# A change to a kernel

A Trainium2 kernel in Tile. Each change is traced through the code before it is run; then its result is given, and at the end why.

## The inputs

From the reference program:

~~~python
D_MODEL = 2048
BATCH = 1
SEQ = 512
DEPTH = 1
DEC_BATCH = 8
DEC_SEQ = 16
PAST_LEN = 256
CHUNK = 64
MIX_WIDTH = D_MODEL
CONV_WIDTH = MIX_WIDTH // 2
CONV_KERNEL = 31
CONV_STATE = CONV_KERNEL - 1
HG_WIDTH = MIX_WIDTH - CONV_WIDTH
HG_HEAD_DIM = 128
HG_HEADS = HG_WIDTH // HG_HEAD_DIM
HG_BLOCK = CHUNK // 4
D_FF = ((8 * D_MODEL + 767) // 768) * 256
IN_COLS = 2 * CONV_WIDTH + 4 * HG_WIDTH
SPLITS = [CONV_WIDTH, 2 * CONV_WIDTH, 2 * CONV_WIDTH + HG_WIDTH,
          2 * CONV_WIDTH + 2 * HG_WIDTH, 2 * CONV_WIDTH + 3 * HG_WIDTH]
ALPHA = (2.0 * DEPTH) ** 0.25
BETA = (8.0 * DEPTH) ** -0.25
LN_EPS = 1e-5
kernel_name = "hymba_conformer_hgrn2_stream_step"
_first_inputs = setup_inputs
_narrow_inputs = setup_inputs
~~~

The reference program's inputs, by name, type and shape:

~~~text
x_prompt: float32 [1, 512, 2048]
x_sample: float32 [8, 16, 2048]
cache_conv: float32 [1, 8, 30, 1024]
state_hgrn: float32 [1, 8, 8, 128, 128]
w_in: float32 [1, 2048, 6144]
b_in: float32 [1, 6144]
w_dw: float32 [1, 31, 1024]
b_dw: float32 [1, 1024]
conv_norm_g: float32 [1, 1024]
conv_norm_b: float32 [1, 1024]
hg_lower_bounds: float32 [2, 1024]
hg_norm_g: float32 [1, 128]
w_out: float32 [1, 2048, 2048]
ln1_g: float32 [1, 2048]
ln1_b: float32 [1, 2048]
w_gate: float32 [1, 2048, 5632]
w_up: float32 [1, 2048, 5632]
w_down: float32 [1, 5632, 2048]
ln2_g: float32 [1, 2048]
ln2_b: float32 [1, 2048]
~~~

## The kernel

This version passes the check below. Parts that the changes do not touch are left out, as marked.

~~~python
from collections import deque
from contextlib import ExitStack
import numpy as np
import concourse.bass as bass
import concourse.tile as tile
from concourse import mybir
from concourse._compat import with_exitstack
F32 = mybir.dt.float32
F32R = mybir.dt.float32r
U8 = mybir.dt.uint8
AF = mybir.ActivationFunctionType
ALU = mybir.AluOpType
AX = mybir.AxisListType
PSUM = bass.MemoryType.PSUM
P = 128
D = 2048
KD = D // P
NTOK = 640
TH = NTOK // 2
SEQ = 512
NB = 8
LB = 16
CW = 1024
CT = CW // P
TAPS = 31
HIST = TAPS - 1
HEADS = 8
DFF = 5632
FT = DFF // P
QUADS = FT // 2
PAIRS_OUT = KD // 2
DOWN = (1, 2, 6, 7, 4, 5, 3)
EARLY = 20
ALPHA = 2.0 ** 0.25
EPS = 1e-5
DEFER = 4
NORM_AT = 6
PRODUCTS = ((1, 2), (6, 7), (5, 3), (4,))
STORED = ((4,), (6, 7), (5, 3))
BUDGET = 2.5
PER_TRANSFER = 84
SHARE = 0.8
SPARE = 1.8
MIXERS = "c0 c1 h0 c2 h1 c3 c4 h2 c5 h3 c6 c7 h4 h5 h6 h7".split()
LEVELS = (2, 4, 8, 16, 32, 64)
C_BIN = 0
C_WDW = C_BIN + 48
C_BDW = C_WDW + CT * TAPS
C_CNG = C_BDW + CT
C_CNB = C_CNG + CT
C_LB = C_CNB + CT
C_NG = C_LB + 2 * HEADS
# ... lines 53 to 56 left out
NPAR = C_L2B + KD
M_ID = 0
M_ONES = M_ID + P
M_PAIRS = M_ONES + P
M_STREAM = M_PAIRS + P
NCON = M_STREAM + NB
@with_exitstack
def kernel_body(ctx, tc, xT, cacheT, s_in, w_in, w_out, w_last, w_gate, w_up, w_down,
# ... lines 65 to 67 left out
    cp = ctx.enter_context(tc.tile_pool(name="cp", bufs=1))
    wp = ctx.enter_context(tc.tile_pool(name="wp", bufs=3))
    xp = ctx.enter_context(tc.tile_pool(name="xp", bufs=1))
    tp = ctx.enter_context(tc.tile_pool(name="tp", bufs=4))
    sp = ctx.enter_context(tc.tile_pool(name="sp", bufs=2))
    dp = ctx.enter_context(tc.tile_pool(name="dp", bufs=1, space=bass.MemoryType.DRAM))
    pg = ctx.enter_context(tc.tile_pool(name="pg", bufs=2, space=PSUM))
    ph = ctx.enter_context(tc.tile_pool(name="ph", bufs=2, space=PSUM))
    def psg():
        return pg.tile([P, 2, 512], F32, tag="g", name="psg")
    def psd():
        return ph.tile([P, 2, 512], F32, tag="h", name="psd")
    def psh():
        return ph.tile([P, 1024], F32, tag="h", name="psh")
    def tmp(shape=(P, NTOK)):
        return tp.tile(list(shape), F32, tag="tmp", name="tmp")
    ctx.enter_context(tc.manual_schedule(engines={mybir.EngineType.PE, mybir.EngineType.DVE, mybir.EngineType.Activation}))
    mixer = ExitStack()
    hp = mixer.enter_context(tc.tile_pool(name="hp", bufs=1))
    par = cp.tile([P, NPAR], F32, name="par")
    con = cp.tile([P, NCON], F32, name="con")
    msk = cp.tile([P, len(LEVELS), P // 2], U8, name="msk")
    def col(i):
        return par[:, i:i + 1]
# ... lines 92 to 95 left out
    eps = cp.tile([P, 1], F32, name="eps")
    vec.memset(eps, EPS)
    warm = cp.tile([P, 1], F32, name="warm")
    def load_constants():
        nc.sync.dma_start(par, params)
        nc.sync.dma_start(con, consts)
        mraw = hp.tile([P, len(LEVELS), P // 2], F32, tag="s0", name="mraw")
        nc.sync.dma_start(mraw, masks)
        pool.tensor_copy(msk, mraw)
    lanes = []
    fillers = deque()
    credit = [0.0]
    def tick(budget=BUDGET):
        credit[0] = min(credit[0], 0.0) + budget
        for g in list(lanes):
            try:
                credit[0] -= next(g)
            except StopIteration:
                lanes.remove(g)
        for g in list(fillers):
            while credit[0] > 0:
                try:
                    cost = next(g)
                except StopIteration:
                    fillers.remove(g)
                    break
                if cost is None:
                    break
                credit[0] -= cost
    def fill():
        try:
            return next(fillers[0])
        except StopIteration:
            fillers.popleft()
            return 0.0
    def finish(g):
        for _ in g:
            pass
    def part(src, hi, lo, lows=None):
        act.copy(hi, src)
        low = lambda: vec.tensor_tensor(lo, src, hi.bitcast(F32), op=ALU.subtract)
        lows.append(low) if lows is not None else low()
    def columns(w, n=4):
        hi, lo = w
        return [(hi[:, P * q:P * (q + 1)], lo[:, P * q:P * (q + 1)]) for q in range(n)]
# ... lines 141 to 145 left out
    def take(ahead=None):
        if ahead is None:
            ahead = len(rings) - 1
        while (feed or sources) and len(ready) <= ahead:
            if not sources:
                sources.append(feed.popleft()())
            src = sources.popleft()
            n = src.shape[-1]
            hi, lo = (rings[0].tile([P, 512], F32R, tag=tag, name=tag, bufs=3 if rings[0] is wp else 1)[:, :n]
# ... lines 155 to 163 left out
    def settle():
        while lows:
            lows.popleft()()
    def feed_weights(*srcs, offset=2500):
        raws = []
        def width(src):
            return src.shape[-1] * (src.shape[1] if len(src.shape) == 3 else 1)
        def raw():
            if not raws:
                with tc.high_priority(offset=offset):
                    t = wp.tile([P, 1024], F32, tag="raw", name="raw")
# ... lines 175 to 187 left out
    def split(kt, half, src, lows=None):
        t = xp.tile([P, 2, TH], F32R, tag=f"x{kt}_{half}", name="x")
        part(src, t[:, 0], t[:, 1], lows)
        return t[:, 0], t[:, 1]
    background = deque()
    since = [0]
    def mac(out, w, x, start, stop):
        since[0] += 3 * len(x)
        if since[0] >= PER_TRANSFER and background:
            since[0] = 0
            background.popleft()()
        for ps, (xh, xl) in zip(out, x):
            pe.matmul(ps, w[0], xh, start=start, stop=False)
            pe.matmul(ps, w[0], xl, start=False, stop=False)
        for ps, (xh, xl) in zip(out, x):
            pe.matmul(ps, w[1], xh, start=False, stop=stop)
    def gemm(xs, out, done, each=None):
        for u in range(4):
            ws = take()
            for q in range(4):
                kt = 4 * u + q
                mac(out, ws[q], xs[kt], kt == 0, kt == KD - 1)
            tick()
            settle()
            if u == 3:
                credit[0] -= done() or 0.0
            if each:
                each(u)
    xs = {}
    def load_x(kt):
        t = tmp()
        with tc.high_priority(offset=5000):
            nc.sync.dma_start(t, xT[:, kt])
        xs[kt] = [split(kt, h, t[:, TH * h:TH * (h + 1)]) for h in range(2)]
    def first_pair(outs):
        load_x(0)
        for u in range(4):
            ws = []
            for i, out in enumerate(outs):
                ws.append(take(0 if u == 0 else 1 if u < 3 else None))
                if u == 0 and i == 0:
                    continue
                for kt in range(4 * u, 4 * u + 4):
                    if kt + 1 < KD and kt + 1 not in xs:
                        load_x(kt + 1)
                    for j in range(2) if u == 0 else (i,):
# ... lines 234 to 239 left out
    lbt = cp.tile([P, 5 * HEADS], F32, name="lbt")
    lm, e0, e1, lb, oml = (lbt[:, HEADS * i:HEADS * (i + 1)] for i in range(5))
    def lower_bounds():
        l0, l1 = par[:, C_LB:C_LB + HEADS], par[:, C_LB + HEADS:C_LB + 2 * HEADS]
        vec.tensor_tensor(lm, l0, l1, op=ALU.max)
        vec.tensor_tensor(e0, l0, lm, op=ALU.subtract)
        vec.tensor_tensor(e1, l1, lm, op=ALU.subtract)
        act.activation(e0, e0, AF.Exp)
        act.activation(e1, e1, AF.Exp)
        vec.tensor_tensor(e1, e0, e1, op=ALU.add)
        vec.reciprocal(e1, e1)
        vec.tensor_tensor(lb, e0, e1, op=ALU.mult)
        vec.tensor_scalar(oml, lb, -1.0, 1.0, op0=ALU.mult, op1=ALU.add)
    def log_rsqrt(dst, v):
        act.activation(dst, v, AF.Ln)
        yield 0.0
        act.activation(dst, dst, AF.Exp, scale=-0.5)
    def newton(dst, v, scr):
        vec.tensor_tensor(scr, dst, dst, op=ALU.mult)
        vec.scalar_tensor_tensor(scr, scr, -0.5, v, op0=ALU.mult, op1=ALU.mult)
        vec.scalar_tensor_tensor(dst, scr, 1.5, dst, op0=ALU.add, op1=ALU.mult)
    def both(ps):
        return ps[:, :, :TH]
    def by_half(t):
        return t.rearrange("p (h n) -> p h n", h=2)
    HALF = QUADS * P
    s_d = {i: [dp.tile([P, HALF], F32, name=f"s{i}_{p}") for p in range(PAIRS_OUT)] for i in (5, 7, 6, 3)}
    def quarter_of(p, r, c):
        return w_down[2 * p + r, :, HALF * c:HALF * (c + 1)]
    def weight_sums():
        for terms in (lambda p: [(5, quarter_of(p, 1, 0), quarter_of(p, 1, 1)),
                                 (7, quarter_of(p, 0, 0), quarter_of(p, 1, 0))],
                      lambda p: [(6, s_d[5][p], quarter_of(p, 0, 0))],
                      lambda p: [(3, s_d[6][p], quarter_of(p, 0, 1))]):
            for p in range(PAIRS_OUT):
                for i, *two in terms(p):
                    for j in range(2):
                        out, x, y = (t[:, HALF // 2 * j:HALF // 2 * (j + 1)] for t in (s_d[i][p], *two))
                        background.append(lambda out=out, x=x, y=y: (act.dma_start(out, x),
                                                                     pool.dma_start(out, y, accum_op=ALU.add)))
    mixed = {}
    def new_mixed(i):
        if i % 2 == 0:
            mixed[i // 2, "pair"] = xp.tile([P, 2, NTOK], F32, tag=f"mx{i // 2}", name="mx")
        mixed[i] = mixed[i // 2, "pair"][:, i % 2]
        return mixed[i]
    def conv_tile(c):
# ... lines 287 to 289 left out
        u = hp.tile([P, HIST + SEQ], F32, tag="u", name="u", bufs=2)
        us = hp.tile([P, NB, HIST + LB], F32, tag="us", name="us", bufs=2)
        pool.memset(u[:, :HIST], 0.0)
        hist = tmp((P, NB, HIST))
        pool.dma_start(hist, cacheT[c])
        pool.tensor_copy(us[:, :, :HIST], hist)
        def streams(ap):
            return ap.rearrange("p (b l) -> p b l", b=NB)
        def gate():
            act.activation(by_half(cv), both(pb), AF.Sigmoid, bias=col(C_BIN + CT + c))
        def glu():
            for out, a, g in ((u[:, HIST:HIST + TH], pa[:, 0, :TH], cv[:, :TH]),
                              (u[:, HIST + TH:], pa[:, 1, :SEQ - TH], cv[:, TH:SEQ]),
                              (us[:, :, HIST:], streams(pa[:, 1, SEQ - TH:TH]), streams(cv[:, SEQ:]))):
                vec.scalar_tensor_tensor(out, a, col(C_BIN + c), g, op0=ALU.add, op1=ALU.mult)
            st = tmp((P, HIST * (NB + 1)))
            pool.tensor_copy(st[:, :HIST], u[:, SEQ:])
            pool.tensor_copy(streams(st[:, HIST:]), us[:, :, LB:])
            pool.dma_start(conv_p[c], st[:, :HIST])
            pool.dma_start(conv_s[c], st[:, HIST:])
            fillers.append(conv_taps(c, u, us))
            return 1.0
        oa, ob = [pa[:, 0, :TH], pa[:, 1, :TH]], [pb[:, 0, :TH], pb[:, 1, :TH]]
# ... lines 313 to 334 left out
    csum = sp.tile([P, NTOK], F32, tag="sums", name="csum")
    def conv_sum(c):
        if c == 1:
            vec.tensor_tensor(csum, mixed[0], mixed[1], op=ALU.add)
        elif c > 1:
            vec.tensor_tensor(csum, csum, mixed[c], op=ALU.add)
    def mean_of(t, out, n):
        for i in range(0, n, TH):
            j = i // TH
            pe.matmul(out[:, 512 * j:512 * j + TH], ones, t[:, i:i + TH], start=True, stop=True)
    def conv_norm():
# ... lines 346 to 348 left out
        mv, *spare = [sp.tile([P, NTOK], F32, tag=tag, name="cn") for tag in ("xr", "xr", "sums")]
        act.activation(by_half(mv), by_half_ps(mean), AF.Copy, scale=float(D // CW))
        yield 0.0
        for c in range(CT + 2):
            if c < CT:
                vec.tensor_tensor(mixed[c], mixed[c], mv, op=ALU.subtract)
            if c == 2:
                vec.tensor_copy(csum, spare[0])
            elif c > 2:
                vec.tensor_tensor(csum, csum, spare[c % 2], op=ALU.add)
            if 0 < c <= CT:
# ... lines 360 to 362 left out
        mean_of(csum, var, NTOK)
        rs, (v, sc) = csum, spare
        act.activation(by_half(v), by_half_ps(var), AF.Identity, bias=eps, scale=float(D // CW))
        yield from log_rsqrt(rs, v)
        yield 0.0
        newton(rs, v, sc)
        yield 2.2
        for c in range(CT + 2):
            if c < CT:
                vec.tensor_tensor(mixed[c], mixed[c], rs, op=ALU.mult)
            if c > 1:
                vec.tensor_tensor(mixed[c - 2], mixed[c - 2], spare[c % 2], op=ALU.mult)
# ... lines 375 to 378 left out
    def by_half_ps(ps):
        return ps.rearrange("p (h n) -> p h n", h=2)[:, :, :TH]
    qm = hp.tile([P, NB, P], F32, name="qm")
    pool.memset(qm, 0.0)
    def silu_from(ps, dst, bias):
        sg = tmp()
        act.activation(by_half(sg), both(ps), AF.Sigmoid, bias=bias)
        vec.scalar_tensor_tensor(by_half(dst), both(ps), bias, by_half(sg), op0=ALU.add, op1=ALU.mult)
    def wide(tag):
        return sp.tile([P, NTOK], F32, tag=tag, name=tag, bufs=1)
    def blk(t, c):
        return t[:, P * c:P * (c + 1)]
    def chunks(t, n):
        return t[:, :P * n].rearrange("p (c t) -> p c t", t=P)
    def transposed(src, dst=None):
        ps = psh()
        for c in range(5):
            pe.transpose(blk(ps, c), blk(src, c), ident)
        if dst is not None:
            act.copy(dst, ps[:, :NTOK])
        return ps
    def head(h, each=None):
        nt = 2 * CT + h
        f, k, q, late = wide("a0"), wide("a1"), wide("a2"), {}
        def out():
            ps = psg()
            return ps, [ps[:, 0, :TH], ps[:, 1, :TH]]
        def forget():
            sf = tmp()
            act.activation(by_half(sf), both(pf), AF.Sigmoid, bias=col(C_BIN + nt + HEADS))
            vec.tensor_scalar(f, sf, oml[:, h:h + 1], lb[:, h:h + 1], op0=ALU.mult, op1=ALU.add)
            vec.tensor_scalar(k, f, -1.0, 1.0, op0=ALU.mult, op1=ALU.add)
            return 0.8
        def query():
            silu_from(pq, q, col(C_BIN + nt))
            lanes.append(recurrence(h, f, k, q, late))
            return 0.8
        def value():
            late["v"] = wide("a4")
            act.activation(by_half(late["v"]), both(pi), AF.Identity, bias=col(C_BIN + nt + 2 * HEADS))
        def output_gate():
            late["g"] = wide("a7")
            silu_from(pgt, late["g"], col(C_BIN + nt + 3 * HEADS))
            return 0.8
# ... lines 423 to 430 left out
    def recurrence(h, f, k, q, late):
        s0 = hp.tile([P, NB, P], F32, tag="s0", name="s0")
        pool.dma_start(s0, s_in[:, h].rearrange("b k v -> k b v"))
        a = wide("a3")
        def upper(t, c, m):
            return blk(t, c).rearrange("p (b two m) -> p b two m", two=2, m=m)[:, :, 1]
# ... lines 437 to 451 left out
        tt = hp.tile([P, NTOK], F32, tag="tt", name="tt")
# ... lines 453 to 457 left out
        yield 0.9
        vt, kt = wide("a6"), wide("a5")
        for i, m in enumerate(LEVELS):
            if m == 16:
# ... lines 462 to 488 left out
        for g in range(2):
            vm = tmp((P, 4, P))
            vec.tensor_tensor(vm, blk(vt, 4).unsqueeze(1).to_broadcast([P, 4, P]),
                               smask[:, 4 * g:4 * g + 4].unsqueeze(2).to_broadcast([P, 4, P]), op=ALU.mult)
# ... lines 493 to 498 left out
        st = hp.tile([P, 4, P], F32, tag="st", name="st")
# ... lines 500 to 517 left out
        pool.dma_start(hg_s[:, h].rearrange("b k v -> k b v"), s0)
        sq = tmp()
        act.activation(sq, po[:, :NTOK], AF.Square)
        yield -1.5
        sm = hp.tile([P, 3, 5], F32, tag="sm", name="sm", bufs=2)
        ms, rs, sc = sm[:, 0], sm[:, 1], sm[:, 2]
        vec.tensor_reduce(ms, chunks(sq, 5), AX.X, ALU.add)
        vec.tensor_scalar(ms, ms, 1.0 / P, EPS, op0=ALU.mult, op1=ALU.add)
        act.activation(rs, ms, AF.Sqrt)
        yield 0.8
        vec.reciprocal(rs, rs)
        newton(rs, ms, sc)
        on = tmp()
        vec.tensor_tensor(chunks(on, 5), chunks(po, 5), rs.unsqueeze(2).to_broadcast([P, 5, P]), op=ALU.mult)
        yield 1.2
        pt = transposed(on)
# ... lines 534 to 536 left out
    def stream_blocks(t):
        base = t[:, 0, :LB]
        return bass.AP(base.tensor, base.offset, [list(base.ap[0]), [P + LB, NB], [1, LB]])
    ms = {kt: [None, None] for kt in range(KD)}
    def split_mixed(kt, h):
        ms[kt][h] = split(kt, h, mixed[kt][:, TH * h:TH * (h + 1)])
    def split_early(u):
        for kt in range(4 * u, min(4 * u + 4, KD - 1)):
            split_mixed(kt, 0)
        if u == 0:
            raw = wp.tile([P, 1024], F32, tag="raw", name="raw")
            nc.sync.dma_start(raw[:, :DEFER * P], w_last)
            last_w.extend(hp.tile([P, HIST + SEQ], F32R, tag="u", name="wl", bufs=2) for _ in range(2))
            part(raw[:, :DEFER * P], *(t[:, :DEFER * P] for t in last_w))
    last_w = []
    def split_second():
        for kt in range(KD - 1):
            split_mixed(kt, 1)
            yield 0.8
# ... lines 556 to 559 left out
        tiles = (CT + i, i) if job[0] == "c" else [2 * CT + HEADS * g + i for g in (1, 0, 2, 3)]
# ... lines 561 to 563 left out
    for h in range(2):
        for n in range(KD):
            for u in range(2):
                feed_weights(w_out[n][:, u, :1024 - P * (u == 1 and h == 0 and n < DEFER)])
    products = [((w_gate, w_up)[i % 2][i // 2], i < EARLY) for i in range(2 * QUADS)]
    for wq, _ in products[:EARLY]:
# ... lines 570 to 573 left out
    for job in MIXERS[1:]:
        i = int(job[1])
        if job[0] == "h":
            if i == NORM_AT:
                while fillers:
                    fill()
                lanes.append(conv_norm())
            head(i, split_early if i == HEADS - 1 else None)
            continue
        while taps_done[0] < i - 1:
            fill()
        conv_tile(i)
    fillers.append(split_second())
    res = {}
    hs = {kt: [None, None] for kt in range(KD)}
    def half(t, h):
        return t[:, TH * h:TH * (h + 1)]
    def res_pair(p, h):
        return res[p][:, :, TH * h:TH * (h + 1)]
    def pair_tmp():
        return tmp((P, 2, TH))
    def accumulate(sums, t, first):
        if first:
            vec.tensor_copy(sums, t)
        else:
            vec.tensor_tensor(sums, sums, t, op=ALU.add)
    def project(h, sums):
# ... lines 601 to 603 left out
        for p in range(KD // 2):
            ps = psg()
            xr = sp.tile([P, 2, TH], F32, tag="xr", name="xr")
            pool.dma_start(xr, xT[:, 2 * p:2 * p + 2, TH * h:TH * (h + 1)])
            wait = h == 0 and 2 * p < DEFER
            for j in range(2):
                kt = 0
                while kt < KD - wait:
# ... lines 612 to 616 left out
                    settle()
            pend.append((p, ps, xr))
            if wait and 2 * p + 2 < DEFER:
                continue
            if wait:
                while lanes:
                    tick(SPARE)
                split_mixed(KD - 1, 0)
                split_mixed(KD - 1, 1)
                for p2, ps2, _ in pend:
                    for j in range(2):
                        mac([ps2[:, j, :TH]], wl[2 * p2 + j], [ms[KD - 1][h]], False, True)
                while fillers:
                    fill()
            for p2, ps2, xr2 in pend:
                if h == 0:
                    res[p2] = xp.tile([P, 2, NTOK], F32, tag=f"mx{p2}", name="res")
# ... lines 634 to 637 left out
    def mean_pair(sums, out):
        for j in range(2):
            pe.matmul(out, ones, sums[:, j], start=j == 0, stop=j == 1)
    def across(t):
        return t.unsqueeze(1).to_broadcast([P, 2, TH])
    h_d = [dp.tile([P, 2, NTOK], F32, name=f"h_d{p}") for p in range(KD // 2)]
    PAIRS = [0, 4, 1, 5, 2, 6, 3, 7]
    def norm1(h, sums):
# ... lines 646 to 664 left out
        t = pair_tmp()
        rs, (v, sc) = sums[:, 0], (t[:, 0], t[:, 1])
        act.activation(v, var[:, :TH], AF.Identity, bias=eps)
        yield from log_rsqrt(rs, v)
        yield 0.0
        newton(rs, v, sc)
        yield 1.2
        lows = deque()
        def run(n=4):
            n = min(n, len(lows))
            for _ in range(n):
                lows.popleft()()
            return 0.45 * n
        def affine(p):
            r = res_pair(p, h)
            for j in range(2):
                n = 2 * p + j
                act.activation(r[:, j], r[:, j], AF.Identity, bias=col(C_L1B + n), scale=col(C_L1G + n))
                if h == 0 or n >= KD // 2:
                    hs[n][h] = split(n, h, r[:, j], lows)
            if h == 1:
                pool.dma_start(h_d[p], res[p])
        if h == 0:
            for i, p in enumerate(PAIRS):
                r = res_pair(p, h)
                cost = 0.7 + run()
                vec.tensor_tensor(r, r, across(rs), op=ALU.mult)
                if i:
                    affine(PAIRS[i - 1])
                yield cost
            affine(p)
        else:
            for i in range(0, KD // 2, 2):
                for p in PAIRS[i:i + 2]:
                    r = res_pair(p, h)
                    vec.tensor_tensor(r, r, across(rs), op=ALU.mult)
                yield 1.5
                affine(PAIRS[i])
# ... lines 703 to 715 left out
    def pair_sums():
        return sp.tile([P, 2, TH], F32, tag="sums", name="sums")
    for h in range(2):
        sums = pair_sums()
        project(h, sums)
        lanes.append(norm1(h, sums))
    mixer.close()
    gp = ctx.enter_context(tc.tile_pool(name="gp", bufs=5))
    rings.append(gp)
    KH = KD // 2
    b11, b21 = [hs[k][0] for k in range(KH)], [hs[KH + k][0] for k in range(KH)]
    t1, t2, t3, t4 = [], [], [], []
    def combine(k):
        lower, upper = res[k // 2][:, k % 2], res[k // 2 + KH // 2][:, k % 2]
        h11, h12, h21, h22 = half(lower, 0), half(lower, 1), half(upper, 0), half(upper, 1)
        ta, tb = pair_tmp(), pair_tmp()
        vec.tensor_tensor(ta[:, 0], h12, h11, op=ALU.subtract)
        vec.tensor_tensor(ta[:, 1], h22, ta[:, 0], op=ALU.subtract)
        vec.tensor_tensor(tb[:, 0], h22, h12, op=ALU.subtract)
        vec.tensor_tensor(tb[:, 1], ta[:, 1], h21, op=ALU.subtract)
        return ta, tb
    def combined(k, ta, tb, lows):
        m = xp.tile([P, 2, 2, TH], F32R, tag=f"mx{k // 2 + KH // 2 * (k % 2)}", name="t12")
        part(ta, m[:, 0], m[:, 1], lows)
        t1.append((m[:, 0, 0], m[:, 1, 0]))
        t2.append((m[:, 0, 1], m[:, 1, 1]))
        m = sp.tile([P, 2, TH], F32R, tag=f"a{k}", name="t3", bufs=1)
        part(tb[:, 0], m[:, 0], m[:, 1], lows)
        t3.append((m[:, 0], m[:, 1]))
        t4.append(split(k, 1, tb[:, 1], lows))
    later = deque()
    def follow(budget=SHARE):
        spent = 0.0
        while later and spent < budget:
            cost, f = later.popleft()
            f()
            spent += cost
        return spent
    def product(out, x, s):
        for q, c in enumerate(take()):
            k = 4 * s + q
            mac([out], c, [x[k]], k == 0, k == KH - 1)
        settle()
        follow()
    def early(store):
        ps = psg()
        for s in range(2):
            product(ps[:, 0, :TH], b11, s)
            product(ps[:, 1, :TH], b21, s)
            if s == 0:
                tick()
        t = pair_sums()
        def first():
            act.copy(t[:, 0], ps[:, 0, :TH])
        def second():
            vec.tensor_tensor(t[:, 1], t[:, 0], ps[:, 1, :TH], op=ALU.add)
            pool.dma_start(store, t)
        later.extend([(SHARE, first), (0.4, second)])
        tick()
    def feed_quad(wq, stored):
        for s in range(2):
            a, mixes = {}, {}
            def mix(x, y, op):
                t = gp.tile([P, 512], F32, tag="S", name="S")
                vec.tensor_tensor(t, x, y, op=op)
                return t
            def raw(name, s=s, a=a):
                if not a:
                    with tc.high_priority(offset=2500):
                        for i in range(2):
                            t = wp.tile([P, 1024], F32, tag="raw", name="raw")
                            nc.sync.dma_start(t, wq[s, i])
                            a[f"1{i + 1}"], a[f"2{i + 1}"] = t[:, :512], t[:, 512:]
                return a[name]
            def s1(name, mixes=mixes, raw=raw):
                mixes[1] = mix(raw("21"), raw("22"), ALU.add)
                return raw(name)
            def s2(mixes=mixes, raw=raw):
                mixes[2] = mix(mixes[1], raw("11"), ALU.subtract)
                return mixes[2]
            forms = {
                1: lambda raw=raw: raw("11"),
                2: lambda s1=s1: s1("12"),
                6: s2,
                7: lambda raw=raw: mix(raw("11"), raw("21"), ALU.subtract),
                5: lambda mixes=mixes: mixes[1],
                3: lambda raw=raw, mixes=mixes: mix(raw("12"), mixes[2], ALU.subtract),
                4: (lambda s1=s1: s1("22")) if stored else lambda raw=raw: raw("22"),
            }
            for i in sum(STORED if stored else PRODUCTS, ()):
                feed.append(forms[i])
    banks = [psg, psd]
    def quad(stored, c11, c12, c21, c22, upper, lower):
        groups = PRODUCTS if stored is None else STORED
        bank = {}
        for group in groups:
            banks.reverse()
            ps = banks[0]()
            bank.update((i, ps[:, n, :TH]) for n, i in enumerate(group))
        operand = {1: b11, 2: b21, 3: b22, 4: t4, 5: t1, 6: t2, 7: t3}
        u, u2 = pair_sums(), pair_sums()
        p1 = u[:, 0]
        def add(out, x, i, op=ALU.add):
            return 0.4, lambda: vec.tensor_tensor(out, x, bank[i], op=op)
        sums = {
            2: [(0.0, lambda: act.copy(p1, bank[1])), add(c11, p1, 2)],
            7: [add(u[:, 1], p1, 6), add(u2[:, 0], u[:, 1], 7)],
            3: [add(c22, u2[:, 0], 5), add(u2[:, 1], u[:, 1], 5), add(c12, u2[:, 1], 3), (0.7, upper)],
        }
        sums.setdefault(4 if stored is None else 7, []).append(add(c21, u2[:, 0], 4, ALU.subtract))
        if stored is not None:
            pool.dma_start(p1, stored[:, 0])
            pool.dma_start(c11, stored[:, 1])
        for s in range(2):
            for i in sum(groups, ()):
                product(bank[i], operand[i], s)
                if s == 1:
                    later.extend(sums.get(i, []))
                    for f in after:
                        f()
        later.append((0.7, lower))
    act_d = [dp.tile([P, 2, NTOK], F32, name=f"act_d{j}") for j in range(QUADS)]
    t1_d = [dp.tile([P, 2, TH], F32, name=f"t1_d{jj}") for jj in range(QUADS // 2)]
    t2_d = [dp.tile([P, 2, TH], F32, name=f"t2_d{jj}") for jj in range(QUADS // 2)]
    def swiglu(j):
        stored = early_d[2 * j:2 * j + 2] if 2 * j < EARLY else [None, None]
        g = [sp.tile([P, NTOK], F32, tag="xr", name="gu") for _ in range(2)]
        def silu(e):
            sg = tmp()
            act.activation(sg, g[e], AF.Sigmoid)
            later.append((0.7, lambda: vec.tensor_tensor(g[e], g[e], sg, op=ALU.mult)))
        quad(stored[0], half(g[0], 0), half(g[0], 1), half(g[1], 0), half(g[1], 1),
             lambda: silu(0), lambda: silu(1))
        v = [tmp() for _ in range(2)]
        def store(e):
            vec.tensor_tensor(g[e], g[e], v[e], op=ALU.mult)
            pool.dma_start(act_d[j][:, e], g[e])
        if j == QUADS - 1:
            after.append(begin)
        quad(stored[1], half(v[0], 0), half(v[0], 1), half(v[1], 0), half(v[1], 1),
             lambda: store(0), lambda: store(1))
    spaces = ([("x", k) for k in (*range(4), *range(8, 12))] + [("a", k) for k in range(4)] +
                   [("y", k) for k in (*range(8, 12), *range(4))] + [("x", k) for k in (*range(4, 8), *range(12, 16))] +
                   [("y", k) for k in (*range(12, 16), *range(4, 8))])
    ops = {i: [] for i in DOWN}
    progress = [-1, 0, 0]
    def space(n):
        kind, k = spaces[n % len(spaces)]
        if kind == "a":
            return sp.tile([P, 2, TH], F32R, tag=f"a{k}", name="b", bufs=1)
        return xp.tile([P, 2, TH], F32R, tag=f"x{k}_{int(kind == 'y')}", name="b")
    def loads(i, jj):
        parts = {1: ("11",), 2: ("21",), "t1": ("12", "11"), 6: ("22", "t1"), 7: ("22", "12"), 4: ("t2", "21"),
                 5: ("t1",), 3: ("22",)}[i]
        if i in (5, 3):
            tags = ["pre"]
        elif i == "t1":
            tags = [("a4", "a5"), ("a6", "a7")][jj % 2]
        elif len(parts) == 1:
            tags = [("tmp", "pre")[jj % 4 < 2]]
        else:
            tags = [("pre", "xr"), ("tmp", "tmp")][jj % 2]
        out = []
        for tag, name in zip(tags, parts):
            if tag == "pre":
                t = gp.tile([P, 2, TH], F32, tag="pre", name="pre", bufs=2)
            elif tag == "xr":
                t = sp.tile([P, 2, TH], F32, tag="xr", name="pre2")
            elif tag[0] == "a":
                t = sp.tile([P, 2, TH], F32, tag=tag, name="pre1", bufs=1)
            else:
                t = pair_tmp()
            if name in ("t1", "t2"):
                pool.dma_start(t, (t1_d, t2_d)[name == "t2"][jj])
            else:
                (act if i == "t1" else pool).dma_start(t, half3(act_d[jj + QUADS // 2 * (int(name[0]) - 1)], int(name[1]) - 1))
            out.append(t)
        return out
    def half3(t, h):
        return t[:, :, TH * h:TH * (h + 1)]
    summed = [0]
    def prepare(i):
        nth = DOWN.index(i)
        ahead = 2 if i in (5, 3) else 4
        got, coming = deque(), deque(range(QUADS // 2))
        spare = len(spaces) // 2 - QUADS // 2
        for jj in range(QUADS // 2):
            while len(got) < ahead and coming and (i != 6 or summed[0] > coming[0]):
                got.append(loads(i, coming.popleft()))
            while not got:
                yield None
                if summed[0] > coming[0]:
                    got.append(loads(i, coming.popleft()))
            if jj == 0:
                yield None
            t, *others = got.popleft()
            for o in others:
                vec.tensor_tensor(t, t, o, op=ALU.subtract)
                yield 0.85
            while nth and (progress[0] < nth - 1 or jj >= spare and progress[0] == nth - 1 and
                           (progress[1] < PAIRS_OUT - 1 or progress[2] < 4)):
                yield None
            hi, lo = (space(QUADS * nth + 2 * jj + n) for n in range(2))
            act.copy(hi, t)
            if i == 6:
                act.dma_start(t2_d[jj], t)
            yield None
            vec.tensor_tensor(lo, t, hi.bitcast(F32), op=ALU.subtract)
            ops[i].extend((hi[:, e], lo[:, e]) for e in range(2))
            yield 0.85
    def first_sums():
        t = None
        for jj in range(QUADS // 2 + 1):
            coming = loads("t1", jj) if jj < QUADS // 2 else None
            yield None
            if t is not None:
                vec.tensor_tensor(t[0], t[0], t[1], op=ALU.subtract)
                yield 0.85
                yield None
                act.dma_start(t1_d[jj - 1], t[0])
                summed[0] = jj
            yield None
            yield None
            t = coming
    def begin():
        if not fillers:
            fillers.append(prepare(DOWN[0]))
        fill()
    def down_weights(i, p, j, n):
        w = {1: lambda: quarter_of(p, 0, 0), 2: lambda: quarter_of(p, 0, 1), 4: lambda: quarter_of(p, 1, 1)}
        return (w[i]() if i in w else s_d[i][p])[:, P * j:P * (j + n)]
    def runs(i):
        if i == DOWN[0]:
            return [(range(q, q + 4), [(j, min(4, QUADS - j)) for j in range(0, QUADS, 4)]) for q in (0, 4)]
        return [((p,), [(j, min(8, QUADS - j)) for j in range(0, QUADS, 8)]) for p in range(PAIRS_OUT)]
    def feed_down(i):
        for group, turns in runs(i):
            for j, n in turns:
                step = 2 if n == 4 else 1
                for p in group[::step]:
                    feed_weights(*(down_weights(i, p + e, j, n) for e in range(step)))
    acts = []
    early_d = []
    after = []
    for wq, stored in products:
        feed_quad(wq, stored)
    for i in DOWN:
        feed_down(i)
    for i in range(EARLY):
        early_d.append(dp.tile([P, 2, TH], F32, name=f"early{i}"))
        early(early_d[i])
    while lanes:
        tick()
    b22 = [hs[KH + k][1] for k in range(KH)]
    for j in range(QUADS):
        swiglu(j)
    after.clear()
    def quarter(p, r, h):
        return res[p][:, r, TH * h:TH * (h + 1)]
    def down(i, done, between=None):
        nth = DOWN.index(i)
        progress[:] = [nth, 0, 0]
        if i != DOWN[-1]:
            fillers.append(prepare(DOWN[nth + 1]))
        bank = {}
        for group, turns in runs(i):
            for p in group:
                if len(group) == 1:
                    bank[p] = one_bank()
                elif p % 2 == 0:
                    pair = bank_pair()
                    bank.update({p: pair[:, 0], p + 1: pair[:, 1]})
            for j0, n in turns:
                for p in group:
                    progress[1] = p
                    if i == DOWN[0] and j0 == 4 * (1 + p % 4):
                        res[p] = xp.tile([P, 2, NTOK], F32, tag=f"mx{p}", name="res")
                        act.dma_start(res[p], h_d[p])
                    if nth == 0 and p == 0 and j0 == 4:
                        fillers.append(first_sums())
                    j = j0
                    while j < j0 + n:
                        while len(ops[i]) < min(j + 4, QUADS):
                            fill()
                        for w in take():
                            mac([bank[p]], w, [ops[i][j]], j == 0, j == QUADS - 1)
                            j += 1
                        progress[2] = j // 2
                        tick(1.0 - follow())
                        settle()
                        if between is not None and p == PAIRS_OUT - 1:
                            between.popleft()() if between else None
                    if j == QUADS:
                        for q in ([p] if len(group) == 1 else [p - 1, p] if p % 2 else []):
                            later.extend(done(q, bank[q]))
    def bank_pair():
        banks.reverse()
        return banks[0]()[:, :, :TH]
    def one_bank():
        return bank_pair()[:, 0]
    def add(out, x, i=ALU.add, cost=0.5):
        return cost, lambda: vec.tensor_tensor(out, out, x, op=i)
    def twice(x):
        return x.unsqueeze(1).to_broadcast([P, 2, TH])
    def lower(p):
        return res[p][:, 1].rearrange("p (h t) -> p h t", h=2)
    def done1(p, x):
        two = res[p].rearrange("p r (h t) -> p r h t", h=2)
        return [(0.85, lambda r=r, op=op: vec.scalar_tensor_tensor(two[:, r], two[:, r], ALPHA, twice(x),
                                                                   op0=ALU.mult, op1=op))
                for r, op in ((0, ALU.add), (1, ALU.subtract))]
    def done2(p, x):
        return [add(quarter(p, 0, 0), x)]
    def done6(p, x):
        return [add(lower(p), twice(x), cost=0.85), add(quarter(p, 0, 1), x, ALU.subtract)]
    def done7(p, x):
        return [add(lower(p), twice(x), ALU.subtract, cost=0.85)]
    sums0 = []
    def done4(p, x):
        if p == 0:
            sums0.append(pair_sums())
        return [add(quarter(p, 1, 0), x, ALU.subtract),
                (0.85, lambda: accumulate(sums0[0], res_pair(p, 0), p == 0))]
    first = []
    def done5(p, x):
        if p == 0:
            first.append(sp.tile([P, 2, TH], F32, tag="xr", name="first"))
        return [add(quarter(p, 1, 1), x), add(quarter(p, 0, 1), x, ALU.subtract),
                (0.5, lambda: accumulate(first[0][:, 0], quarter(p, 1, 1), p == 0))]
    def pivot():
        mean = one_bank()
        pe.matmul(mean, ones, first[0][:, 0], start=True, stop=True)
        m = first[0][:, 1]
        act.activation(m, mean, AF.Copy, scale=2.0)
        yield 0.0
        for p in range(PAIRS_OUT):
            r = res_pair(p, 1)
            vec.tensor_tensor(r, r, across(m), op=ALU.subtract)
            yield 0.85
    def norm2_first(sums):
        yield 0.0
        mean = one_bank()
        mean_pair(sums, mean)
        squares = deque()
        for p in range(PAIRS_OUT + 2):
            if p < PAIRS_OUT:
                r = res_pair(p, 0)
                vec.tensor_tensor(r, r, across(mean), op=ALU.subtract)
            yield 0.85
            if p > 1:
                accumulate(sums, squares.popleft(), p == 2)
            if 0 < p <= PAIRS_OUT:
                squares.append(pair_tmp())
                act.activation(squares[-1], res_pair(p - 1, 0), AF.Square)
            yield 0.85
        var = one_bank()
        mean_pair(sums, var)
        t = pair_tmp()
        rs, (v, sc) = sums[:, 0], (t[:, 0], t[:, 1])
        act.activation(v, var, AF.Identity, bias=eps)
        yield from log_rsqrt(rs, v)
        yield 0.0
        newton(rs, v, sc)
        yield 1.2
        for p in range(PAIRS_OUT + 1):
            if p < PAIRS_OUT:
                normed(p, 0, vec, rs)
            if p:
                scaled(p - 1, 0)
            yield 0.85
    def norm2(h, stat, sums, squares):
        m, v, sc = sums[:, 0], sums[:, 1], squares[:, 0]
        rs = squares[:, 1]
        act.copy(m, stat[0])
        vec.scalar_tensor_tensor(sc, m, -1.0, m, op0=ALU.mult, op1=ALU.mult)
        vec.tensor_tensor(v, sc, stat[1], op=ALU.add)
        vec.tensor_scalar(v, v, 0.0, EPS, op0=ALU.max, op1=ALU.add)
        yield from log_rsqrt(rs, v)
        mine = (0, 2, 3, 5, 6, 7)
        if h == 0:
            yield 0.0
        else:
            for p in (1, 4):
                centred(p, h, pool, m)
            for p in mine[:3]:
                centred(p, h, vec, m)
        newton(rs, v, sc)
        if h == 0:
            for p in range(KD // 2 + 1):
                if p < KD // 2:
                    centred(p, h, vec, m)
                    normed(p, h, vec, rs)
                if p:
                    scaled(p - 1, h)
                yield 1.4
            return
        for p in (1, 4):
            normed(p, h, pool, rs)
        for i, p in enumerate(mine):
            if i + 3 < len(mine):
                centred(mine[i + 3], h, vec, m)
            normed(p, h, vec, rs)
            scaled(p, h, vec if p in (5, 7) else None)
            if p in (2, 5):
                scaled(p - 1, h)
    def centred(p, h, eng, m):
        r = res_pair(p, h)
        eng.tensor_tensor(r, r, across(m), op=ALU.subtract)
    def normed(p, h, eng, rs):
        r = res_pair(p, h)
        eng.tensor_tensor(r, r, across(rs), op=ALU.mult)
    def scaled(p, h, second=None):
        r = res_pair(p, h)
        for j in range(2):
            n = 2 * p + j
            g, b = col(C_L2G + n), col(C_L2B + n)
            if j and second is not None:
                second.tensor_scalar(r[:, j], r[:, j], g, b, op0=ALU.mult, op1=ALU.add)
            else:
                act.activation(r[:, j], r[:, j], AF.Identity, bias=b, scale=g)
        nc.sync.dma_start(yT[2 * p:2 * p + 2, :, TH * h:TH * (h + 1)].rearrange("n p t -> p n t"), r)
    follow(1e9)
    for i, done in zip(DOWN, (done1, done2, done6, done7, done4, done5)):
        down(i, done)
        if i == 4:
            follow(1e9)
            lanes.append(norm2_first(sums0[0]))
    follow(1e9)
    lanes.append(pivot())
    sums, squares = pair_sums(), pair_sums()
    stat = []
    def total(j, terms, start, stop):
        for i, t in enumerate(terms):
            pe.matmul(stat[0][j], ones, t, start=start and i == 0, stop=stop and i == len(terms) - 1)
    def square(out, x):
        return 0.0, lambda: act.activation(out, x, AF.Square)
    def done3(p, x):
        r = quarter(p, 0, 1)
        if p == PAIRS_OUT - 1:
            last.append((r, x))
            return []
        pair, sq = res_pair(p, 1), pair_tmp()
        return [add(r, x), square(sq, pair), (0.85, lambda: accumulate(sums, pair, p == 0)),
                (0.85, lambda: accumulate(squares, sq, p == 0))]
    last = []
    def most():
        r, sq = quarter(PAIRS_OUT - 1, 1, 1), tmp((P, TH))
        act.activation(warm, eps, AF.Ln)
        act.activation(sq, r, AF.Square)
        def sum_up():
            pair = bank_pair()
            stat.append([pair[:, 0], pair[:, 1]])
            for j, t, partial in ((0, r, sums), (1, sq, squares)):
                total(j, [partial[:, 0], partial[:, 1], t], True, False)
        return sum_up
    rest = []
    down(DOWN[-1], done3, deque([lambda: None, lambda: None, lambda: rest.append(most()),
                                 lambda: None, lambda: rest.pop()()]))
    (r, x), sq = last[0], tmp((P, TH))
    vec.tensor_tensor(r, r, x, op=ALU.add)
    act.activation(sq, r, AF.Square)
    total(0, [r], False, True)
    total(1, [sq], False, True)
    lanes.append(norm2(1, stat[0], sums, squares))
    while lanes:
        tick()
def _layout(inp):
    f = lambda a: np.ascontiguousarray(a)
    x = np.concatenate([inp["x_prompt"].reshape(SEQ, D), inp["x_sample"].reshape(NB * LB, D)], axis=0)
    def tiles(w):
        n = w.shape[1] // P
        return f(w.reshape(2, 8, P, n, P).transpose(3, 2, 0, 1, 4).reshape(n, P, 2, 1024))
    def quads(w):
        return f(w.reshape(2, 2, 4, P, QUADS, 2, P).transpose(4, 1, 0, 3, 5, 2, 6).reshape(QUADS, 2, 2, P, 1024))
    def cols(v):
        return v.reshape(-1, P).T
    wd = inp["w_dw"][0].reshape(TAPS, CT, P).transpose(2, 1, 0).reshape(P, CT * TAPS)
    params = np.concatenate([
        cols(inp["b_in"][0]), wd, cols(inp["b_dw"][0]), cols(inp["conv_norm_g"][0]), cols(inp["conv_norm_b"][0]),
        cols(inp["hg_lower_bounds"]), cols(inp["hg_norm_g"][0]), cols(inp["ln1_g"][0]), cols(inp["ln1_b"][0]),
        cols(inp["ln2_g"][0]), cols(inp["ln2_b"][0])], axis=1)
    con = np.zeros((P, NCON), np.float32)
    i = np.arange(P)
    con[i, M_ID + i] = 1.0
    con[:, M_ONES:M_ONES + P] = 1.0 / D
    for j in range(2):
        t = 2 * np.arange(P // 2) + j
        con[t, M_PAIRS + P // 2 * j + t // 2] = 1.0
        con[t - j, M_PAIRS + P // 2 * j + t // 2] = 1.0
    con[i, M_STREAM + i // LB] = 1.0
    msk = np.zeros((P, len(LEVELS), P // 2), np.float32)
    for j, m in enumerate(LEVELS):
        t = i.reshape(-1, 2, m)[:, 1].reshape(1, -1)
        msk[:, j] = (i[:, None] // (2 * m) == t // (2 * m)) & ((i[:, None] // m) % 2 == 0)
    return {
        "xT": f(x.reshape(NTOK, KD, P).transpose(2, 1, 0)),
        "cacheT": f(inp["cache_conv"][0].reshape(NB, HIST, CT, P).transpose(2, 3, 0, 1)),
        "s_in": f(inp["state_hgrn"][0]),
        "w_in": tiles(inp["w_in"][0]),
        "w_out": tiles(inp["w_out"][0]),
        "w_last": f(inp["w_out"][0][(KD - 1) * P:, :DEFER * P]),
        "w_gate": quads(inp["w_gate"][0]),
        "w_up": quads(inp["w_up"][0]),
        "w_down": f(inp["w_down"][0].reshape(FT, P, KD, P).transpose(2, 1, 0, 3).reshape(KD, P, FT * P)),
        "params": f(params),
        "consts": con,
        "masks": msk,
    }
_OUTS = [("yT", (KD, P, NTOK)), ("conv_p", (CT, P, HIST)), ("hg_p", (HEADS, P, P)),
         ("conv_s", (CT, P, NB * HIST)), ("hg_s", (NB, HEADS, P, P))]
def kernel(**inputs):
    import concourse.bacc as bacc
    from concourse.bass_utils import run_bass_kernel_spmd
    arrays = _layout({k: np.asarray(v) for k, v in inputs.items()})
    nc = bacc.Bacc("TRN2", target_bir_lowering=False, num_devices=1)
    args = [nc.dram_tensor(n, a.shape, mybir.dt.from_np(a.dtype), kind="ExternalInput").ap()
            for n, a in arrays.items()]
    args += [nc.dram_tensor("o_" + n, s, F32, kind="ExternalOutput").ap() for n, s in _OUTS]
    with tile.TileContext(nc) as tc:
        kernel_body(tc, *args)
    r = run_bass_kernel_spmd(nc, [arrays], core_ids=[0])
    y, cvp, hgp, cvs, hgs = (np.asarray(r.results[0]["o_" + n]) for n, _ in _OUTS)
    y = y.reshape(D, NTOK).T
    return (np.ascontiguousarray(y[:SEQ]).reshape(1, SEQ, D),
            np.ascontiguousarray(y[SEQ:]).reshape(NB, LB, D),
            np.ascontiguousarray(cvp.reshape(CW, HIST).T).reshape(1, 1, HIST, CW),
            np.ascontiguousarray(hgp).reshape(1, 1, HEADS, P, P),
            np.ascontiguousarray(cvs.reshape(CW, NB, HIST).transpose(1, 2, 0)).reshape(1, NB, HIST, CW),
            np.ascontiguousarray(hgs).reshape(1, NB, HEADS, P, P))
~~~

## The check

Each version is built for the chip and then run in the instruction-level simulator with its race detector on. The run must end, and the outputs must be finite and agree with the reference within bounds. A version can fail by a data race, a semaphore race, a deadlock, NaN or inf, wrong values, a read of memory that it has not written, or a refusal by the build. The simulator fills memory that was never written with NaN and refuses most reads of bytes that still belong to an earlier tile. Tile gives a tile its slot at its first write; tiles of one tag take their slots in the order in which the code first writes them, while other ready work may be reordered; a deadlock over slots is found when the kernel is built.

## Change 1, to the kernel above

~~~diff
--- before.py
+++ after.py
@@ -867,10 +867,12 @@
     def loads(i, jj):
         parts = {1: ("11",), 2: ("21",), "t1": ("12", "11"), 6: ("22", "t1"), 7: ("22", "12"), 4: ("t2", "21"),
                  5: ("t1",), 3: ("22",)}[i]
-        if i in (5, 3):
-            tags = ["pre"]
+        if i == 1:
+            tags = ["pre", "pre", "a4", "a5", "a6", "a7", "pre", "pre", "tmp", "tmp", "pre"][jj:jj + 1]
         elif i == "t1":
-            tags = [("a4", "a5"), ("a6", "a7")][jj % 2]
+            tags = [("xr", "xr"), ("a4", "a5")][jj % 2]
+        elif i == 3:
+            tags = ["pre", "a4", "pre", "a5"][jj % 4:jj % 4 + 1]
         elif len(parts) == 1:
             tags = [("tmp", "pre")[jj % 4 < 2]]
         else:
@@ -896,7 +898,7 @@
     summed = [0]
     def prepare(i):
         nth = DOWN.index(i)
-        ahead = 2 if i in (5, 3) else 4
+        ahead = 4
         got, coming = deque(), deque(range(QUADS // 2))
         spare = len(spaces) // 2 - QUADS // 2
         for jj in range(QUADS // 2):
@@ -977,6 +979,8 @@
         progress[:] = [nth, 0, 0]
         if i != DOWN[-1]:
             fillers.append(prepare(DOWN[nth + 1]))
+        fillers.extend(norms)
+        norms.clear()
         bank = {}
         for group, turns in runs(i):
             for p in group:
@@ -1033,7 +1037,7 @@
     sums0 = []
     def done4(p, x):
         if p == 0:
-            sums0.append(pair_sums())
+            sums0.append(sp.tile([P, 2, TH], F32, tag="xr", name="sums0"))
         return [add(quarter(p, 1, 0), x, ALU.subtract),
                 (0.85, lambda: accumulate(sums0[0], res_pair(p, 0), p == 0))]
     first = []
@@ -1056,6 +1060,7 @@
         yield 0.0
         mean = one_bank()
         mean_pair(sums, mean)
+        yield None
         squares = deque()
         for p in range(PAIRS_OUT + 2):
             if p < PAIRS_OUT:
@@ -1068,13 +1073,14 @@
                 squares.append(pair_tmp())
                 act.activation(squares[-1], res_pair(p - 1, 0), AF.Square)
             yield 0.85
+            yield None
         var = one_bank()
         mean_pair(sums, var)
         t = pair_tmp()
         rs, (v, sc) = sums[:, 0], (t[:, 0], t[:, 1])
         act.activation(v, var, AF.Identity, bias=eps)
-        yield from log_rsqrt(rs, v)
-        yield 0.0
+        yield from (None for _ in log_rsqrt(rs, v))
+        yield None
         newton(rs, v, sc)
         yield 1.2
         for p in range(PAIRS_OUT + 1):
@@ -1083,6 +1089,7 @@
             if p:
                 scaled(p - 1, 0)
             yield 0.85
+            yield None
     def norm2(h, stat, sums, squares):
         m, v, sc = sums[:, 0], sums[:, 1], squares[:, 0]
         rs = squares[:, 1]
@@ -1135,11 +1142,12 @@
                 act.activation(r[:, j], r[:, j], AF.Identity, bias=b, scale=g)
         nc.sync.dma_start(yT[2 * p:2 * p + 2, :, TH * h:TH * (h + 1)].rearrange("n p t -> p n t"), r)
     follow(1e9)
+    norms = []
     for i, done in zip(DOWN, (done1, done2, done6, done7, done4, done5)):
         down(i, done)
         if i == 4:
             follow(1e9)
-            lanes.append(norm2_first(sums0[0]))
+            norms.append(norm2_first(sums0[0]))
     follow(1e9)
     lanes.append(pivot())
     sums, squares = pair_sums(), pair_sums()
@@ -1171,6 +1179,7 @@
     rest = []
     down(DOWN[-1], done3, deque([lambda: None, lambda: None, lambda: rest.append(most()),
                                  lambda: None, lambda: rest.pop()()]))
+    assert not fillers and not lanes
     (r, x), sq = last[0], tmp((P, TH))
     vec.tensor_tensor(r, r, x, op=ALU.add)
     act.activation(sq, r, AF.Square)
~~~

### Trace

Step 1. The hunks, in order.
- `loads`: i=1 takes one tag per jj from an 11-entry list over "pre", "a4".."a7" and "tmp". "t1" alternates ("xr","xr") and ("a4","a5"). i=3 takes pre, a4, pre, a5. i=5 falls to the tmp/pre line.
- `prepare`: `ahead = 4` for every i.
- `down`: `fillers.extend(norms)`, then clear.
- `done4`: `sums0` moves from tag "sums" to "xr".
- `norm2_first`: extra `yield None`, and the `log_rsqrt` costs become None.
- Main: `norms` replaces `lanes` after down(4), and an assert on fillers and lanes is added.

Step 2. Sizes. FT=44, QUADS=22, QUADS//2=11, so the 11-entry list covers jj 0..10. Tile [P,2,TH] F32 is 2560 bytes a partition, as is an "xr" [P,640]. "a4".."a7" held `t3`, F32R [P,2,TH], also 2560. No slot grows.

Step 3. Can i=1's loads into a4..a7 meet `t3`, still needed by product 7? `begin` runs after each s=1 product of the last quad, order 1,2,6,7,5,3,4. Call 1 loads jj 0..3 (pre, pre, a4, a5); call 4 loads a6, call 6 loads a7. `act.copy(hi, t)` on the a4 tile comes with call 6, after product 3, while `t3[4..7]` are last read by product 7 at s=1, the fourth. The Pool DMA waits for that PE read, and nothing before it on PE needs the copy. No cycle.

Step 4. i=1's other slots: jj=6 reuses "pre" of 0, loaded at iteration 3; jj=7 and jj=10 take "pre" at iterations 4 and 7, after "pre" tiles of `prepare(2)`. The old tile of jj=6 is consumed before the load's turn; jj=7 and jj=10 wait for reads issued after them, likely without a cycle. "tmp" holds jj 8 and 9 only.

Step 5. first_sums' a4/a5 at jj=1 follow prepare(1)'s a4/a5, read in iterations 2 and 3. `first_sums` is appended at p=0, j0=4, and there `while len(ops[i]) < min(j + 4, QUADS): fill()` forces 8 ops, iterations 0..3, first. So the ACT-issued DMA has its readers ahead of it.

Step 6. first_sums' "xr" tiles. sp has bufs=2, so jj=0,2,4,6,8,10 each fill both slots, and jj−2's pair is subtracted and stored during jj−1's turn. Swiglu's `g` is finished by `follow(1e9)`. Alone, the generator is sound. The other user of "xr" in this period is prepare(6): `tags = [("pre", "xr"), ("tmp", "tmp")][jj % 2]`, one xr at each even jj, four loads ahead, hence two xr tiles at once. Does first_sums end before prepare(6) starts?

Step 7. prepare(6) is appended at the start of down(2). down(1) has 2 groups × 6 turns × 4 p = 48 ticks (assuming `take`, partly left out, gives the four columns of a turn). first_sums enters at tick 5, so it has at most 44 visits. A None ends a visit, and each jj costs four: jj=1 loads at visit 4, jj=2 at visit 8, jj=10 at visit 40.

Step 8. How many of the 44 are lost? `credit[0] = min(credit[0], 0.0) + budget`, with budget 1.0 less `follow()`, and prepare(1) and prepare(2) stand earlier in the list.
- Tick 5: credit 0.45, both copy and yield None, visit 1.
- Tick 6: prepare(1) takes 0.85, prepare(2) takes 0.85, credit −0.7, no visit.
- Tick 7: credit 0.3, prepare(1) takes 0.85, no visit.
- Tick 8: visit 2. The pattern repeats to about tick 12, where prepare(1) ends.
- Ticks 13 to 17: prepare(2) goes on to jj=7, its gate (`spare` = 18−11 = 7). About visit 6 is reached at tick 17.
From there 31 ticks remain, and visit 40 would need 34. The done1 work of the first group (8 items of 0.85) cuts budgets to 0.15 for about eight ticks besides. first_sums therefore enters down(2) near jj=6 or 7, with `summed` around 5 or 6.

Step 9. In down(2) the fillers are first_sums, then prepare(6) (prepare(2) before them if unfinished). At its first visit `summed[0] > coming[0]` holds for 0..3, so prepare(6) loads at once: xr for jj=0 and xr for jj=2. At iteration 1 it loads jj=4, another xr. It thus keeps two xr tiles outstanding while data is available.

Step 10. Then first_sums reaches jj=8 (or 10): two tiles of "xr" by `(act if i == "t1" else pool).dma_start(...)`. Tiles of one tag are written in code order, so these wait until prepare(6)'s earlier xr tiles are subtracted. ACT is under `manual_schedule`, and the Trainium skill's DMA page says a semaphore wait happens on the issuing sequencer before dispatch, so ACT stops at this DMA.

Step 11. Who frees the slots? The DVE subtract of prepare(6)'s later xr tile, say jj=4, or jj=2. Before it on DVE stands the lo subtract of the preceding iteration, which reads `hi` from `act.copy(hi, t)`. Unless prepare(6) got that far between two first_sums loads, that copy lies after the blocked DMA on ACT. One iteration costs 1.7 to 2.55 credit, and first_sums returns every 4 or 5 ticks with first claim, so prepare(6) cannot have caught up. ACT waits for DVE and DVE for ACT: a cycle. Formerly "t1" had a4..a7 to itself.

Step 12. prepare(3): pre and a4/a5 reuse each come an iteration after the old tile's last read. `sums0` in xr: prepare(4) must finish at p=0, j=20 of down(4), before done4 runs. `first` takes the second xr. Two slots suffice there.

Step 13. norm2_first as a filler costs about 26 credit; done5, prepare(3), done3 and pivot add about 44, against 96 ticks, so the assert probably holds. Its `mean` holds one PSUM slot of four; the other slot of that tag still turns over as done5's adds run.

Step 14. Weighing: tags for i=1, i=3 and `sums0` close. The xr sharing of first_sums and prepare(6) leads to a circular wait through ACT and DVE. The exact tick at which it occurs rests on counts partly dependent on `take`; the margin is several visits. The forecast is a deadlock over slots, found at the build.

Verdict before the run: it deadlocks (chance of passing: 22 in 100).

### Result

The version deadlocked.

~~~text
DeadlockException: Deadlock detected!
Tile pre_24132 (needed by I-24133, InstDMACopy from kernel.py::893) is waiting for a slot of tag 'pre' (without tag= or offset=, a tile's tag is its name) of pool 'gp' (bufs=2); all of that tag's slots are held by pre_23971, pre_23979.
Tile tmp_24192 (needed by I-24193, InstDMACopy from kernel.py::893) is waiting for a slot of tag 'tmp' (without tag= or offset=, a tile's tag is its name) of pool 'tp' (bufs=4); all of that tag's slots are held by tmp_23975, tmp_23977, tmp_23983, tmp_23985.
Tile pre2_23973 (needed by I-23974, InstDMACopy from kernel.py::891) is waiting for a slot of tag 'xr' of pool 'sp' (bufs=2); all of that tag's slots are held by pre2_23967, pre2_23969.
Tile raw_24165 (needed by I-24166, InstDMACopy from kernel.py::180) is waiting for a slot of tag 'raw' (without tag= or offset=, a tile's tag is its name) of pool 'wp' (bufs=3); all of that tag's slots are held by raw_24045, raw_24076, raw_24117.
If the tiles on a line above must be live at the same time, raise bufs= for their tag or give some of them another tag.
  line 1243, in kernel: with tile.TileContext(nc) as tc:
~~~

## Trying a fix

Steps 6 and 11 found the shared "xr"; the message shows the opposite direction. `pre2_23967` and `pre2_23969` are `first_sums`' pair, `pre2_23973` is `prepare(6)`'s "t1" load. DVE meets its subtract before the pair's, issued a round later. `first_sums` needs slots of its own.

~~~diff
--- before.py
+++ after.py
@@ -871,5 +871,5 @@
             tags = ["pre", "pre", "a4", "a5", "a6", "a7", "pre", "pre", "tmp", "tmp", "pre"][jj:jj + 1]
         elif i == "t1":
-            tags = [("xr", "xr"), ("a4", "a5")][jj % 2]
+            tags = [("a4", "a5"), ("a6", "a7")][jj % 2]
         elif i == 3:
             tags = ["pre", "a4", "pre", "a5"][jj % 4:jj % 4 + 1]
~~~

`first_sums` leaves "xr" to `prepare(6)`. The new risk is meeting `prepare(1)` in a6 and a7. Those tiles are read in iterations 4 and 5; `first_sums` loads its second pair at visit 4, and `prepare(1)`, ahead of it in `fillers`, has by then issued both reads. Tick costs stay the same. What remains is a later fault hidden so far: `sums0` in "xr", or `norm2_first` holding a PSUM slot. Chance of passing: 76 in 100.

The patched version passed the check.

The run confirms that the build no longer deadlocks and that the outputs agree; the patched version was not run on a chip. The patch cures the fault by ending the sharing of "xr". It gives up one line of the change, the move of `first_sums` to ("xr", "xr") and a4/a5. The other hunks passed only together, so none of them is proven alone.

## Why change 1 failed

A pair that one generator holds across its yields must not fill a tag from which another generator's earlier instruction on the same in-order engine needs a slot. The two slots of the tag are `bufs=2` of pool sp, and the order on DVE is the order in which the code issues, since `manual_schedule` names that engine. Before the change `first_sums` loaded only into a4 to a7, so its pairs took no slot of "xr" while `prepare(6)` ran.

On a chip. The build stops while the instructions are being ordered, so no program exists and nothing reaches a chip.

The trace in hindsight. The forecast was right, but the cycle was traced the wrong way round. Step 6 decided it: `first_sums` and `prepare(6)` share tag xr with two slots.

Step 10 is false here: "these wait until prepare(6)'s earlier xr tiles are subtracted". The waiter is a Pool DMA of `prepare(6)`, and the holders are a pair of `first_sums`.

Step 11 is false: "ACT waits for DVE and DVE for ACT". The blocking order is on DVE alone. Step 14 repeats the error with "a circular wait through ACT and DVE". Step 11's "1.7 to 2.55 credit" is also wrong: `prepare(6)` has one extra operand, so an iteration yields 0.85 twice, 1.7 in all.

Step 8's count leaned on an assumed spending of credit and on `take`. Its `summed` of 5 or 6 fits the message, since four loads at once need at least 4. The patched version keeps the other hunks and passed, which bears out for the check that the moves cleared in steps 3, 4, 12 and 13 do no harm; it does not prove their counts.

To carry over. When a change puts two interleaved generators on one tag, check whether one holds all its slots across a yield before its releasing instruction, while the other can issue, earlier on the same in-order engine, an instruction that needs a slot of that tag.
